# A change to a kernel

A Trainium2 kernel in raw Bass. Each change is traced through the code before it is run; then its result is given, and at the end why.

## The inputs

From the reference program:

~~~python
D_MODEL = 1024
BATCH = 1
SEQ = 256
DEPTH = 1
DEC_BATCH = 8
DEC_SEQ = 1
PAST_LEN = 2048
PAGE_SIZE = 128
D_MIX = D_MODEL
D_GMLP = D_MIX // 2
D_LRU = D_MIX - D_GMLP
GMLP_GROUPS = 4
GMLP_GROUP_DIM = D_GMLP // GMLP_GROUPS
CHUNK = 128
LRU_HEADS = 8
LRU_HEAD_DIM = D_LRU // LRU_HEADS
CONV_W = 4
LRU_C = 8.0
N_EXPERTS = 32
TOP_K = 4
D_FF_EXPERT = D_MODEL
SWIGLU_LIMIT = 7.0
SWIGLU_ALPHA = 1.702
PLE_DIM = 256
EPS = 1e-6
D_IN = 2 * D_GMLP + 2 * D_LRU
kernel_name = "hymba_gmlp_rglru_moe_decode_step"
F32 = jnp.float32
_drawn_inputs = setup_inputs
def setup_inputs(seed: int = 0) -> dict:
    key = jax.random.key(seed)
    ks = iter(jax.random.split(key, 40))
    nrm = lambda shape, s=1.0: jax.random.normal(next(ks), shape, F32) * s
    gain = lambda shape: 1.0 + nrm(shape, 0.05)
    u = jax.random.uniform(next(ks), (DEPTH, D_LRU), F32, 0.9, 0.999)
    s_root = u ** (1.0 / LRU_C)
    lam = jnp.log(s_root) - jnp.log1p(-s_root)
    return {
        "x_prompt": nrm((BATCH, SEQ, D_MODEL)),
        "x_sample": nrm((DEC_BATCH, DEC_SEQ, D_MODEL)),
        "state_conv": nrm((DEPTH, DEC_BATCH, CONV_W - 1, D_LRU)),
        "state_lru": nrm((DEPTH, DEC_BATCH, D_LRU), 0.5),
        "p_prompt": nrm((DEPTH, BATCH, SEQ, PLE_DIM)),
        "p_sample": nrm((DEPTH, DEC_BATCH, DEC_SEQ, PLE_DIM)),
        "g_mix": gain((DEPTH, D_MODEL)),
        "w_in": nrm((DEPTH, D_MODEL, D_IN), D_MODEL ** -0.5),
        "g_v": gain((DEPTH, D_GMLP)),
        "w_s": nrm((DEPTH, GMLP_GROUPS, CHUNK, CHUNK), 0.5 * CHUNK ** -0.5),
        "b_s": 1.0 + nrm((DEPTH, GMLP_GROUPS, CHUNK), 0.1),
        "conv_w": nrm((DEPTH, CONV_W, D_LRU), CONV_W ** -0.5),
        "conv_b": nrm((DEPTH, D_LRU), 0.01),
        "w_a": nrm((DEPTH, LRU_HEADS, LRU_HEAD_DIM, LRU_HEAD_DIM), LRU_HEAD_DIM ** -0.5),
        "b_a": nrm((DEPTH, LRU_HEADS, LRU_HEAD_DIM), 0.01),
        "w_x": nrm((DEPTH, LRU_HEADS, LRU_HEAD_DIM, LRU_HEAD_DIM), LRU_HEAD_DIM ** -0.5),
        "b_x": nrm((DEPTH, LRU_HEADS, LRU_HEAD_DIM), 0.01),
        "lam": lam,
        "g_oa": gain((DEPTH, D_GMLP)),
        "g_ob": gain((DEPTH, D_LRU)),
        "w_out": nrm((DEPTH, D_MIX, D_MODEL), D_MIX ** -0.5),
        "g_ffn": gain((DEPTH, D_MODEL)),
        "w_r": nrm((DEPTH, D_MODEL, N_EXPERTS), D_MODEL ** -0.5),
        "b_r": nrm((DEPTH, N_EXPERTS), 0.01),
        "w1": nrm((DEPTH, N_EXPERTS, D_MODEL, 2 * D_FF_EXPERT), D_MODEL ** -0.5),
        "b1": nrm((DEPTH, N_EXPERTS, 2 * D_FF_EXPERT), 0.01),
        "w2": nrm((DEPTH, N_EXPERTS, D_FF_EXPERT, D_MODEL), D_FF_EXPERT ** -0.5),
        "b2": nrm((DEPTH, N_EXPERTS, D_MODEL), 0.01),
        "g_ple": gain((DEPTH, D_MODEL)),
        "w_pg": nrm((DEPTH, D_MODEL, D_MODEL), D_MODEL ** -0.5),
        "b_pg": nrm((DEPTH, D_MODEL), 0.01),
        "w_pp": nrm((DEPTH, PLE_DIM, D_MODEL), PLE_DIM ** -0.5),
        "g_final": gain((D_MODEL,)),
    }
def setup_inputs(seed=0):
    import zlib
    import numpy as np
    out = dict(_drawn_inputs(seed))
    spreads = {}
    factors = {'b_a': 21.362,
     'b_x': 5.457,
     'b_r': 2.996,
     'b1': 8.0,
     'b2': 8.0,
     'g_ple': 8.0,
     'b_pg': 64.0}
    for name, (base, spread) in spreads.items():
        noise = np.random.default_rng([zlib.crc32(name.encode()), seed]).standard_normal(out[name].shape)
        drawn = base * np.exp(spread * noise) if base else spread * noise
        out[name] = __import__('jax').numpy.asarray(drawn.astype(out[name].dtype))
    for name, factor in factors.items():
        out[name] = (out[name] * factor).astype(out[name].dtype)
    return out
~~~

## The kernel

This version passes the check below. Parts that the changes do not touch are left out, as marked.

~~~python
from contextlib import ExitStack
import concourse.bass as bass
from concourse import mybir
ALU = mybir.AluOpType
ACT = mybir.ActivationFunctionType
AX = mybir.AxisListType
F32 = mybir.dt.float32
BF16 = mybir.dt.bfloat16
I32 = mybir.dt.int32
P = 128
VECTOR_ROWS = {"g_mix": (0, 8), "g_ffn": (8, 8), "g_ple": (16, 8), "conv_w": (24, 16), "conv_b": (40, 4),
               "lam": (44, 4), "b_a": (48, 4), "b_x": (52, 4), "g_oa": (56, 4), "g_ob": (60, 4)}
N_VECTOR_ROWS = 64
def decode_step(nc, a, out):
    SEQ, D = a["x_prompt"].shape[1:]
    NS = a["x_sample"].shape[0]
    DL = a["state_lru"].shape[2]
    NE, FF2 = a["w1"].shape[1], a["w1"].shape[3]
    FF = FF2 // 2
    PLE = a["w_pp"].shape[1]
    TAPS = a["conv_w"].shape[1]
    HEADS, HD = a["w_a"].shape[1], a["w_a"].shape[2]
    GROUPS = a["w_s"].shape[1]
    EPS = 1e-6
    LRU_C = 8.0
    LIMIT, ALPHA = 7.0, 1.702
    TOP_K = 4
    T = SEQ + NS
    TILES = [(t, P) for t in range(SEQ // P)] + [(SEQ // P, NS)]
    NT = len(TILES)
    KD = D // P
    NB = DL // P
    HALF = 512
    assert D == 2 * HALF and FF == D and SEQ == 2 * P and GROUPS == NB and HD * 2 == P
    CAP = 64
    MAX_ROUNDS = -(-T // CAP)
    STEPS = NE * MAX_ROUNDS
    W1_SLOTS, W2_SLOTS = KD, FF // P // 2
    SLOTS = W1_SLOTS + W2_SLOTS
    MIX_ORDER, MIX_BANKS = (0, 2, 1), (0, 2, 4)
    GATE_ORDER, GATE_BANKS = (0, 2, 1), (0, 2, 4)
    TURN_BANKS = ((4, 5, 6, 7, 2, 3, 0, 1), (5, 6, 7, 0, 1, 4, 2, 3))
    ACT_CHUNKS, DVE_CHUNKS = ((1, 3, 5, 7), (4, 5, 7)), ((0, 2, 4, 6), (0, 1, 2, 3, 6))
    LOGIT_BANKS = (5, 6, 7)
    EMBED_BANKS = ((4, 0), (6, 7), (1, 1))
    HN_COUNT = {0: 3, 2: 4, 1: 5}
    PARTS = 3
    with ExitStack() as ctx:
        def sb(name, shape, dt=F32, stack=ctx):
            return stack.enter_context(nc.sbuf_tensor(name, shape, dt))
        def sem(name):
            return ctx.enter_context(nc.semaphore(name))
        bank = [ctx.enter_context(nc.psum_tensor(f"bank{i}", [P, HALF], F32)) for i in range(8)]
        ring = sb("ring", [P, SLOTS, FF2])
        h = sb("h", [P, NT, D])
        hn = sb("hn", [P, NT, D])
        nT = sb("nT", [P, KD, T])
        b1_parts = sb("b1_parts", [P, FF2], BF16)
        ident = sb("ident", [P, P])
        head_sum = sb("head_sum", [P, NB, 2 * NB])
        group_sum = sb("group_sum", [P, GROUPS, GROUPS])
# ... lines 62 to 67 left out
        share = sb("share", [P, NT, STEPS + 1])
        eps_col = sb("eps_col", [P, 1])
        sumsq = sb("sumsq", [P, NT])
        squares = sb("squares", [P, 2])
        rms = sb("rms", [P, NT])
        rstd = sb("rstd", [P, NT])
        n_steps = sb("n_steps", [P, 2], I32)
        y = sb("y", [P, HALF])
        early = ExitStack()
        xpad = sb("xpad", [P, NB, 3 + SEQ + 4 * NS], stack=early)
        conv = sb("conv", [P, NB, SEQ + 4 * NS], stack=early)
        early.close()
        mix = ExitStack()
        NL = NE + TOP_K
        router_words = NT * (2 * NL + 5 * NE + NE // 2 + 8 + 2) + 8 + NT * PLE + PLE // P * T + 280 + 64
        lg = sb("lg", [P, NT, NL], stack=mix)
        top = sb("top", [P, NT, 8], stack=mix)
        left = sb("left", [P, NT, NL], stack=mix)
        picked = sb("picked", [P, NT, NE], stack=mix)
        picked_b = sb("picked_b", [P, NT, NE], BF16, stack=mix)
        ex = sb("ex", [P, NT, NE], stack=mix)
        negmax = sb("negmax", [P, NT], stack=mix)
        exsum = sb("exsum", [P, NT], stack=mix)
        cw = sb("cw", [P, NT, NE], stack=mix)
        lg_raw = sb("lg_raw", [P, NT, NE], stack=mix)
        slot1 = sb("slot1", [P, NT, NE], stack=mix)
        rounds = sb("rounds", [P, 8], stack=mix)
        p_rows = sb("p_rows", [P, NT, PLE], stack=mix)
        pT = sb("pT", [P, PLE // P, T], stack=mix)
        sb("rest_of_early", [P, 280], stack=mix)
        yb = sb("yb", [P, NB, T], stack=mix)
        ya = sb("ya", [P, NB, T], stack=mix)
        xc = sb("xc", [P, NB, T], stack=mix)
        ug = sb("ug", [P, NB, T], stack=mix)
        rg = sb("rg", [P, NB, T], stack=mix)
        ig = sb("ig", [P, NB, T], stack=mix)
        decay = sb("decay", [P, NB, T], stack=mix)
        th = sb("th", [P, NB, T], stack=mix)
        vt = sb("vt", [P, NT, DL], stack=mix)
# ... lines 107 to 112 left out
        sums = sb("sums", [2 * NB, T], stack=mix)
        past = sb("past", [32, DL], stack=mix)
        pastT = sb("pastT", [P, NB, 32], stack=mix)
        wab = sb("wab", [P, NB, P], stack=mix)
        wxb = sb("wxb", [P, NB, P], stack=mix)
# ... lines 118 to 120 left out
        lamt = sb("lamt", [P, 8, NB], stack=mix)
        wr = sb("wr", [P, KD, NE], stack=mix)
        br_row = sb("br_row", [P, NE], stack=mix)
        mix.close()
        moe = ExitStack()
        sb("under_router", [P, router_words], stack=moe)
        split1 = ExitStack()
        rest1 = sb("rest1", [P, D], stack=split1)
# ... lines 129 to 165 left out
        past_in = sem("past_in")
# ... lines 167 to 186 left out
        turned = sem("turned")
        vecT_ready = sem("vecT_ready")
        pastT_ready = sem("pastT_ready")
# ... lines 190 to 234 left out
        logits_made = sem("logits_made")
        logits_taken = sem("logits_taken")
# ... lines 237 to 279 left out
        def vcol(name, k):
            return vecT[:, VECTOR_ROWS[name][0] + k:VECTOR_ROWS[name][0] + k + 1]
        def halves(n):
            return slice(n * HALF, (n + 1) * HALF)
        block = ctx.enter_context(nc.Block())
        @block.sync
        def _(sp):
            def load(dst, src, s, single_elements=False):
                sp.dma_start(dst, src, allow_slow_non_contiguous=single_elements).then_inc(s, 16)
            def load_w_in(g, k0, k1, s):
                c = (2, 1, 3, 0)[g]
                load(w_in[g][:, k0:k1, :],
                     a["w_in"][0].rearrange("(k p) n -> p k n", p=P)[:, k0:k1, c * DL:(c + 1) * DL], s)
# ... lines 293 to 329 left out
            def load_slot(j, e):
                if j < W1_SLOTS:
                    src = a["w1"][0][bass.ds(e, 1)][:, j * P:(j + 1) * P, :].rearrange("e p n -> p (e n)")
                    sp.dma_start(ring[:, j, :], src).then_inc(slot_in[j], 16)
                else:
                    m = j - W1_SLOTS
                    src = a["w2"][0][bass.ds(e, 1)][:, 2 * m * P:(2 * m + 2) * P, :].rearrange(
                        "e (q p) n -> p (e q) n", p=P)
                    sp.dma_start(ring[:, j, :].rearrange("p (q n) -> p q n", q=2), src).then_inc(slot_in[j], 16)
# ... lines 339 to 388 left out
        def _(pool):
            pool_count = [0]
            def link(ins):
                pool_count[0] += 1
                ins.then_inc(pool_done, 1)
                pool.wait_ge(pool_done, pool_count[0])
# ... lines 395 to 400 left out
            pool.iota(slot_no[:], pattern=[[0, 2], [1, CAP]], base=0, channel_multiplier=0,
                      allow_small_or_imprecise_dtypes=True).then_inc(consts, 1)
            pool.wait_ge(ws_in, 16)
            for g in range(GROUPS):
# ... lines 405 to 421 left out
        def _(act):
            count = [0]
            def link(ins):
                count[0] += 1
                ins.then_inc(act_done, 1)
                act.wait_ge(act_done, count[0])
            def square_rows(t, rows, junk):
                link(act.activation(junk[0:rows, :], h[0:rows, t, :], ACT.Square, accum_out=sumsq[0:rows, t:t + 1]))
            def root_means(first=0, last=NT, step=1):
                tiles = slice(first, last, step)
                act.activation(rms[:, tiles], sumsq[:, tiles], ACT.Sqrt, bias=eps_col[:], scale=1.0 / D
                               ).then_inc(rms_ready, 1)
            def take_nT(stage, gain, banks):
                for k in ACT_CHUNKS[stage]:
                    act.wait_ge(rows_turned, stage * KD + k + 1)
                    act.activation(nT[:, k, :], bank[banks[k]][:, 0:T], ACT.Identity,
                                   scale=vcol(gain, k)).then_inc(nT_act, 1)
# ... lines 439 to 458 left out
            act.wait_ge(lam_abs_ready, 1)
            act.activation(lamt[:, 2, :], lamt[:, 1, :], ACT.Exp, scale=-1.0).then_inc(lam_exp_ready, 1)
            act.wait_ge(turned, 3)
            act.activation(wsT[:].rearrange("p g t -> p (g t)"), bank[7][:], ACT.Copy).then_inc(wsT_ready, 1)
            def take_gelu(dst, group, blocks):
                for blk in blocks:
                    act.wait_ge(z_made, group * NB + blk + 1)
                    act.activation(dst[:, blk, :], bank[blk][:, 0:T], ACT.Gelu_apprx_tanh).then_inc(z_taken, 2)
            def take_gate(dst, bias, first):
                for blk in range(NB):
                    act.wait_ge(gates_made, first + blk + 1)
                    act.activation(dst[:, blk, :], bank[4 + blk][:, 0:T], ACT.Sigmoid, bias=vcol(bias, blk)
                                   ).then_inc(gates_taken, 1)
# ... lines 472 to 485 left out
            act.activation(th[:], th[:], ACT.Sqrt).then_inc(mult_ready, 1)
            for t, rows in TILES:
                act.wait_ge(v_turned, t + 1)
                act.activation(vt[0:rows, t, :], bank[4 + t][0:rows, :], ACT.Square).then_inc(vsq_ready, 1)
            take_gelu(yb, 2, (1, 2))
            act.wait_ge(vss_ready, NT)
            act.activation(vss[:], vss[:], ACT.Sqrt, bias=eps_col[:], scale=1.0 / P).then_inc(vrms_ready, 1)
            take_gelu(yb, 2, (3,))
            act.wait_ge(news_turned, 1)
            act.activation(news_rows[:], bank[7][0:36, :], ACT.Copy).then_inc(news_taken, 1)
            take_gelu(ug, 3, (0,))
            act.wait_ge(ybss_made, 1)
            act.activation(sums[:], bank[7][0:2 * NB, 0:T], ACT.Sqrt, bias=eps_col[0:2 * NB, :], scale=1.0 / HD
                           ).then_inc(ybrms_ready, 1)
            take_gelu(ug, 3, (1, 2, 3))
            act.wait_ge(yass_made, 1)
            act.activation(sums[0:GROUPS, :], bank[4][0:GROUPS, 0:T], ACT.Sqrt, bias=eps_col[0:GROUPS, :],
                           scale=1.0 / P).then_inc(yarms_ready, 1)
            for k in range(PLE // P):
                act.wait_ge(p_turned, k + 1)
                act.activation(pT[:, k, :], bank[2 + k][:, 0:T], ACT.Copy).then_inc(pT_ready, 1)
            act.wait_ge(stored, 16 * 6)
            for i, t in enumerate(MIX_ORDER[:2]):
                act.wait_ge(h_added, i + 1)
                square_rows(t, TILES[t][1], junk1)
            root_means(0, NT, 2)
            def high_part(t, rows):
                act.wait_ge(hn_ready, HN_COUNT[t])
                act.activation(x_parts[0:rows, 0, t, :] if t < 2 else xs_parts[0:rows, :], hn[0:rows, t, :], ACT.Copy
                               ).then_inc(parts_h if t < 2 else xs_h, 1)
            def middle_part(t):
                act.wait_ge(parts_r, t + 1)
                act.activation(x_parts[:, 1, t, :], rest[t][:], ACT.Copy).then_inc(parts_h, 1)
            act.wait_ge(moe_zeroed, 1)
            high_part(0, P)
            act.wait_ge(h_added, NT)
            square_rows(1, P, junk1)
            root_means(1, 2)
            take_nT(1, "g_ffn", TURN_BANKS[1])
            middle_part(0)
            high_part(1, P)
            act.wait_ge(negmax_ready, 1)
            for t in range(NT):
                act.activation(ex[:, t, :], lg[:, t, 0:NE], ACT.Exp, bias=negmax[:, t:t + 1]).then_inc(ex_ready, 1)
            high_part(2, NS)
            middle_part(1)
            act.wait_ge(xs_low_ready, 1)
            act.activation(xs_mid[:], hn[0:NS, 2, :], ACT.Copy).then_inc(xs_h, 1)
            act.wait_ge(xs_h, 2)
            act.activation(xs_parts[32:32 + NS, :], xs_mid[:], ACT.Copy).then_inc(xs_h, 1)
            act.wait_ge(wpick_turned, 1)
# ... lines 537 to 555 left out
            for t in range(2):
                act.wait_ge(tail_turned, 2 * t + 2)
                for c in range(4):
                    act.activation(nT[:, 4 + c, t * P:(t + 1) * P], bank[3 + 4 * t][:, c * P:(c + 1) * P],
                                   ACT.Identity, scale=vcol("g_ple", 4 + c)).then_inc(tail_nT_act, 1)
            for t, rows in TILES:
                act.wait_ge(h_added, n * (2 * NT) + NT + 2 * t + 2)
                square_rows(t, rows, y_out[:, t, :])
            root_means()
            for i, t in enumerate(GATE_ORDER):
                rows = TILES[t][1]
                for m in range(2):
                    act.wait_ge(plebias_ready, 2 * i + m + 1)
# ... lines 569 to 579 left out
        def _(dve):
            count = [0]
            def link(ins):
                count[0] += 1
                ins.then_inc(dve_done, 1)
                dve.wait_ge(dve_done, count[0])
            dve.memset(eps_col[:], EPS).then_inc(zeroed, 1)
            dve.memset(sumsq[:], 1.0).then_inc(zeroed, 1)
            dve.memset(wab[:], 0.0).then_inc(zeroed, 1)
# ... lines 589 to 606 left out
            link(dve.memset(share[:], 0.0))
            dve.wait_ge(turned, 1)
            dve.tensor_copy(vecT[:], bank[0][:, 0:N_VECTOR_ROWS]).then_inc(vecT_ready, 1)
            def norm_rows(tiles):
                for t in tiles:
                    rows = TILES[t][1]
                    dve.tensor_scalar(hn[0:rows, t, :], h[0:rows, t, :], rstd[0:rows, t:t + 1], None, ALU.mult
                                      ).then_inc(hn_ready, 1)
            def take_nT(stage, gain, banks):
                for k in DVE_CHUNKS[stage]:
                    dve.wait_ge(rows_turned, stage * KD + k + 1)
                    dve.tensor_scalar(nT[:, k, :], bank[banks[k]][:, 0:T], vcol(gain, k), None, ALU.mult
                                      ).then_inc(nT_dve, 1)
            dve.wait_ge(rms_ready, 1)
            dve.reciprocal(rstd[:], rms[:]).then_inc(rstd_ready, 1)
            dve.wait_ge(rstd_ready, 1)
            norm_rows((0, 2))
            dve.wait_ge(vecT_ready, 1)
            take_nT(0, "g_mix", TURN_BANKS[0])
            dve.wait_ge(turned, 2)
            dve.tensor_copy(pastT[:].rearrange("p b r -> p (b r)"), bank[1][:, 0:NB * 32]).then_inc(pastT_ready, 1)
            dve.wait_ge(pastT_ready, 1)
            sam = xpad[:, :, 3 + SEQ:].rearrange("p b (s k) -> p b s k", k=4)
            for blk in range(NB):
                link(dve.tensor_copy(sam[:, blk, :, 0:3],
                                     pastT[:, blk, 0:3 * NS].rearrange("p (s k) -> p s k", k=3)))
            L = [lamt[:, j, :] for j in range(8)]
            lam = vecT[:, VECTOR_ROWS["lam"][0]:VECTOR_ROWS["lam"][0] + NB]
            link(dve.tensor_scalar(L[0], lam, -1.0, None, ALU.mult))
            link(dve.tensor_tensor(L[1], lam, L[0], ALU.max))
# ... lines 637 to 666 left out
            dve.tensor_scalar(L[7], L[5], -LRU_C, None, ALU.mult).then_inc(decay_ready, 1)
            dve.wait_ge(bs_in, 48)
            dve.wait_ge(consts, 1)
            for g in range(GROUPS):
                dve.tensor_scalar(w00_diag[0:NS, g, :], ident[0:NS, 0:NS], w00[0:NS, g:g + 1], None, ALU.mult)
            dve.tensor_copy(head_back.rearrange("p (j d) -> p j d", j=2 * NB),
                            ident[0:2 * NB, 0:2 * NB].unsqueeze(2).to_broadcast([2 * NB, 2 * NB, HD]))
            dve.tensor_scalar(bs_rows[:, SEQ:T], ones_b[0:GROUPS, 0:NS], bs_rows[:, 0:1], None, ALU.mult
                              ).then_inc(bs_ready, 1)
            for r in range(MAX_ROUNDS):
                for q in range(PARTS):
                    dve.tensor_copy(expert_pick[NE * q:NE * (q + 1), r * NE:(r + 1) * NE], ident[0:NE, 0:NE])
            link(dve.memset(expert_pick[0:PARTS * NE, STEPS:STEPS + 1], 0.0))
            dve.wait_ge(gates_taken, 2 * NB)
            dve.tensor_tensor(ig[:], ig[:], xc[:], ALU.mult)
            dve.wait_ge(lru_act, NB)
            a2 = conv[:, :, 0:T]
            link(dve.tensor_tensor(a2, decay[:], decay[:], ALU.mult))
            dve.wait_ge(lru_act, 2 * NB)
# ... lines 686 to 690 left out
            for blk in range(NB):
                dve.tensor_tensor_scan(rg[:, blk, 0:SEQ], decay[:, blk, 0:SEQ], ig[:, blk, 0:SEQ], 0.0,
                                       ALU.mult, ALU.add)
            link(dve.tensor_tensor(rg[:, :, SEQ:T], decay[:, :, SEQ:T], pastT[:, :, 3 * NS:4 * NS], ALU.mult))
            link(dve.tensor_tensor(rg[:, :, SEQ:T], rg[:, :, SEQ:T], ig[:, :, SEQ:T], ALU.add))
            for t, rows in TILES:
                dve.wait_ge(vsq_ready, t + 1)
                dve.tensor_reduce(vss[0:rows, t, :], vt[0:rows, t, :].rearrange("p (g d) -> p g d", g=GROUPS),
# ... lines 699 to 705 left out
            link(dve.reciprocal(vss[:], vss[:]))
            for t, rows in TILES:
                for g in range(GROUPS):
                    cols = slice(g * P, (g + 1) * P)
# ... lines 710 to 718 left out
            for blk in range(NB):
                dve.wait_ge(ybrstd_made, blk + 1)
                dve.scalar_tensor_tensor(out=yb[:, blk, :], in0=yb[:, blk, :], scalar=vcol("g_ob", blk),
                                         in1=bank[4 + blk][:, 0:T], op0=ALU.mult, op1=ALU.mult).then_inc(yb_ready, 1)
            for g in range(GROUPS):
                dve.wait_ge(s_made, g + 1)
                dve.wait_ge(z_taken, 2 * (3 * NB + g + 1))
                link(dve.tensor_tensor(ya[:, g, :], bank[4 + g][:, 0:T], ug[:, g, :], ALU.mult))
                dve.tensor_tensor(xc[:, g, :], ya[:, g, :], ya[:, g, :], ALU.mult).then_inc(yasq_ready, 1)
            dve.memset(lg[:], 0.0)
            link(dve.memset(lg_raw[:], 0.0))
            link(dve.memset(lg[:, :, NE:NL], 3.0e38))
            dve.wait_ge(yarms_ready, 1)
            dve.reciprocal(sums[0:GROUPS, :], sums[0:GROUPS, :]).then_inc(yarstd_ready, 1)
            for g in range(GROUPS):
                dve.wait_ge(yarstd_made, g + 1)
                dve.scalar_tensor_tensor(out=ya[:, g, :], in0=ya[:, g, :], scalar=vcol("g_oa", g),
                                         in1=bank[4 + g][:, 0:T], op0=ALU.mult, op1=ALU.mult).then_inc(ya_ready, 1)
            dve.memset(xs_parts[:], 0.0).then_inc(moe_zeroed, 1)
            dve.memset(wpick[:], 0.0)
            for i, t in enumerate(MIX_ORDER):
                if i == 2:
                    dve.wait_ge(rms_ready, 2)
                    link(dve.reciprocal(rstd[:, 0:NT:2], rms[:, 0:NT:2]))
                    dve.wait_ge(b1_ready, 1)
                    norm_rows((0, 2))
                dve.wait_ge(mixed_made, i + 1)
                if t < 2:
# ... lines 747 to 752 left out
                            r0 = 32 * (2 * q + m)
                            ins = dve.tensor_tensor(h[0:NS, 2, halves(m)], bank[MIX_BANKS[t]][r0:r0 + NS, :],
                                                    h[0:NS, 2, halves(m)], ALU.add)
                            if q == 0:
                                link(ins)
                ins.then_inc(h_added, 1)
            take_nT(1, "g_ffn", TURN_BANKS[1])
            dve.wait_ge(rms_ready, 3)
            link(dve.reciprocal(rstd[:, 1:2], rms[:, 1:2]))
            dve.wait_ge(logits_made, 1)
            dve.wait_ge(router_in, 32)
            for t, rows in TILES:
                ins = dve.scalar_tensor_tensor(out=lg[0:rows, t, 0:NE], in0=bank[LOGIT_BANKS[t]][0:rows, 0:NE],
                                               scalar=rstd[0:rows, t:t + 1], in1=br_row[0:rows, :], op0=ALU.mult,
                                               op1=ALU.add)
            link(ins)
            for t in range(NT):
                link(dve.max(top[:, t, :], lg[:, t, :]))
            dve.tensor_scalar(negmax[:], top[:, :, TOP_K], -1.0, None, ALU.mult).then_inc(negmax_ready, 1)
            for t in range(NT):
                link(dve.match_replace(left[:, t, :], top[:, t, :], lg[:, t, :], -3.0e38))
            link(dve.tensor_tensor(picked[:], left[:, :, 0:NE], lg[:, :, 0:NE], ALU.is_lt))
            dve.tensor_copy(picked_b[:], picked[:]).then_inc(picked_ready, 1)
            norm_rows((1,))
            dve.wait_ge(ex_ready, NT)
            link(dve.tensor_tensor(cw[:], ex[:], picked[:], ALU.mult))
            link(dve.tensor_reduce(exsum[:], cw[:], AX.X, ALU.add))
            link(dve.reciprocal(exsum[:], exsum[:]))
            for t in range(NT):
                ins = dve.tensor_scalar(cw[:, t, :], cw[:, t, :], exsum[:, t:t + 1], None, ALU.mult)
            link(ins)
            dve.wait_ge(xs_h, 1)
            dve.tensor_tensor(hn[0:NS, 2, :], hn[0:NS, 2, :], xs_parts[0:NS, :], ALU.subtract
# ... lines 786 to 795 left out
            def make_places(r):
                cols = slice(r * NE, (r + 1) * NE)
                shift = -1.0 - CAP * r
                for q in range(PARTS):
                    dve.tensor_scalar(pos[32 * q:32 * q + NS, 2, cols], slot1[0:NS, 2, :], shift, None, ALU.add)
                dve.tensor_copy(share[:, 0:2, cols], cw[:, 0:2, :])
                dve.tensor_copy(share[0:NS, 2, cols], cw[0:NS, 2, :])
                link(dve.tensor_scalar(pos[:, 0:2, cols], slot1[:, 0:2, :], shift, None, ALU.add))
            def make_pick(step):
                for t, rows in ((0, P), (1, P), (2, PARTS * 32)):
                    ins = dve.tensor_scalar(pick[0:rows, t, :], slot_no[0:rows, 0:CAP],
                                            pos[0:rows, t, bass.ds(step, 1)], None, ALU.is_equal)
                ins.then_inc(pick_ready, 1)
            def make_b1_pick(step):
                dve.tensor_scalar(b1_pick[0:PARTS * NE, :], ones_b[0:PARTS * NE, 0:CAP],
                                  expert_pick[0:PARTS * NE, bass.ds(step, 1)], None, ALU.mult
                                  ).then_inc(b1_pick_ready, 1)
            def make_xgT(step):
                dve.wait_ge(gathered, step + 1)
                dve.tensor_tensor(xgT[:], bank[3][:].rearrange("p (k s) -> p k s", k=KD),
                                  g_ffn_wide, ALU.mult).then_inc(xgT_ready, 1)
# ... lines 817 to 837 left out
            def add_tile(t, rows, first_bank, products, added):
                dve.wait_ge(spread, products)
                dve.wait_ge(h_added, added)
                for m in range(2):
                    src = bank[first_bank + m]
                    dve.tensor_tensor(h[0:rows, t, halves(m)], src[0:rows, :], h[0:rows, t, halves(m)], ALU.add
                                      ).then_inc(h_added, 1)
            def add_samples(first_bank, products, added):
                dve.wait_ge(spread, products)
                dve.wait_ge(h_added, added)
                for m in range(2):
                    dve.tensor_tensor(h[0:NS, 2, halves(m)], bank[first_bank][32 * m:32 * m + NS, :],
                                      h[0:NS, 2, halves(m)], ALU.add).then_inc(h_added, 1)
# ... lines 851 to 902 left out
            for i, t in enumerate(GATE_ORDER):
# ... lines 904 to 926 left out
                dve.wait_ge(rms_ready, 4 + i + 1)
                link(dve.reciprocal(rstd[0:rows, t:t + 1], rms[0:rows, t:t + 1]))
                for m in range(2):
                    dve.scalar_tensor_tensor(out=y_out[0:rows, t, halves(m)], in0=h[0:rows, t, halves(m)],
# ... lines 931 to 933 left out
        def _(pe):
            def turn(src, stage, k, tiles):
                for t in tiles:
                    rows = TILES[t][1]
                    ins = pe.transpose(bank[TURN_BANKS[stage][k]][:, t * P:t * P + rows],
                                       src[0:rows, t, k * P:(k + 1) * P], ident[0:rows, 0:rows])
                return ins
            def wait_nT(stage, k):
                if k in ACT_CHUNKS[stage]:
                    pe.wait_ge(nT_act, len(ACT_CHUNKS[0]) * stage + ACT_CHUNKS[stage].index(k) + 1)
                else:
                    pe.wait_ge(nT_dve, len(DVE_CHUNKS[0]) * stage + DVE_CHUNKS[stage].index(k) + 1)
            pe.wait_ge(consts, 1)
            pe.wait_ge(vec_in, 16 * len(VECTOR_ROWS))
            pe.transpose(bank[0][:, 0:N_VECTOR_ROWS], vrows[:], ident[0:N_VECTOR_ROWS, 0:N_VECTOR_ROWS]
                         ).then_inc(turned, 1)
            pe.wait_ge(hn_ready, 2)
            for k in range(4):
                turn(hn, 0, k, (0, 2))
            pe.wait_ge(hn_act, 1)
            pe.wait_ge(vecT_ready, 1)
            for k in range(KD):
                turn(hn, 0, k, (1,) if k < 4 else range(NT)).then_inc(rows_turned, 1)
            pe.wait_ge(past_in, 32)
            wait_nT(0, TURN_BANKS[0].index(1))
            for blk in range(NB):
                ins = pe.transpose(bank[1][:, blk * 32:(blk + 1) * 32], past[:, blk * P:(blk + 1) * P],
                                   ident[0:32, 0:32])
            ins.then_inc(turned, 1)
            def project(b):
                g, blk = b // NB, b % NB
                if b >= 4:
                    pe.wait_ge(z_taken, 2 * (b - 3))
                elif b == 1:
                    pe.wait_ge(pastT_ready, 1)
                if b < 4:
                    wait_nT(0, TURN_BANKS[0].index(b))
                for k in range(KD):
                    if blk == 0 and k % (KD // 2) == 0 and k // (KD // 2) < len(win_in[g]):
                        pe.wait_ge(win_in[g][k // (KD // 2)], 16)
                    wait_nT(0, k)
                    ins = pe.matmul(bank[b % 4][:, 0:T], w_in[g][:, k, blk * P:(blk + 1) * P], nT[:, k, :],
                                    start=(k == 0), stop=(k == KD - 1))
                ins.then_inc(z_made, 1)
            def gates(w, first):
                for blk in range(NB):
                    pe.wait_ge(xc_ready, blk + 1)
                    if first:
                        pe.wait_ge(gates_taken, blk + 1)
                    elif blk == NB - 1:
                        pe.wait_ge(wsT_ready, 1)
                    pe.matmul(bank[4 + blk][:, 0:T], w[:, blk, :], xc[:, blk, :], start=True, stop=True
                              ).then_inc(gates_made, 1)
            for b in range(NB):
                project(b)
            pe.wait_ge(consts, 3 + GROUPS)
            for g in range(GROUPS):
                ins = pe.transpose(bank[7][:, g * P:(g + 1) * P], ws[:, g, :], ident[:])
            ins.then_inc(turned, 1)
            project(NB)
            project(NB + 1)
            pe.wait_ge(gates_in, 64)
            gates(wab, 0)
            project(NB + 2)
            project(NB + 3)
            gates(wxb, NB)
            project(2 * NB)
            pe.wait_ge(z_taken, 2 * 2 * NB)
            pe.wait_ge(gates_taken, 2 * NB)
            for t, rows in TILES:
                for g in range(GROUPS):
                    ins = pe.transpose(bank[4 + t][0:rows, g * P:(g + 1) * P], ya[:, g, t * P:t * P + rows], ident[:])
                ins.then_inc(v_turned, 1)
            project(2 * NB + 1)
            project(2 * NB + 2)
            project(2 * NB + 3)
            pe.wait_ge(news_ready, 1)
            for blk in range(NB):
                ins = pe.transpose(bank[7][0:36, blk * P:(blk + 1) * P], news[:, blk, :], ident[:])
            ins.then_inc(news_turned, 1)
            project(3 * NB)
            project(3 * NB + 1)
            pe.wait_ge(ybsq_ready, 1)
            pe.wait_ge(news_taken, 1)
# ... lines 1018 to 1020 left out
            ins.then_inc(ybss_made, 1)
            project(3 * NB + 2)
            pe.wait_ge(ybrstd_ready, 1)
            pe.wait_ge(vt_ready, NT)
            for blk in range(NB):
                pe.matmul(bank[4 + blk][:, 0:T],
                          head_back[:, blk * P:(blk + 1) * P], sums[:], start=True, stop=True).then_inc(ybrstd_made, 1)
            project(3 * NB + 3)
            pe.wait_ge(bs_ready, 1)
            for g in range(GROUPS):
                cols = slice(g * P, (g + 1) * P)
                s = bank[4 + g]
                pe.wait_ge(yb_ready, g + 1)
                pe.matmul(s[:, 0:T], ident[0:GROUPS, g:g + 1].to_broadcast([GROUPS, P]), bs_rows[:], start=True,
                          stop=False, skip_group_check=True)
                for t in range(2):
                    pe.matmul(s[:, t * P:(t + 1) * P], vt[:, t, cols], wsT[:, g, :], start=False, stop=False,
                              skip_group_check=True)
                pe.matmul(s[:, SEQ:T], vt[0:NS, 2, cols], w00_diag[0:NS, g, :], start=False, stop=True,
                          skip_group_check=True).then_inc(s_made, 1)
            def mixed(t, k, first, last):
                src = ya[:, k, :] if k < NB else yb[:, k - NB, :]
                for m in range(2):
                    ins = pe.matmul(bank[MIX_BANKS[t] + m][:], src[:, t * P:(t + 1) * P], w_out[:, k, halves(m)],
                                    start=first, stop=last)
                return ins
            def small_tile(dst, lhs, w, chunks):
                for c in range(chunks // 2):
                    for q in range(2):
                        for m in range(2):
                            k = q * (chunks // 2) + c
                            r0 = 32 * (2 * q + m)
                            ins = pe.matmul(dst[r0:r0 + NS, :], lhs(k), w[:, k, halves(m)], start=(c == 0),
                                            stop=(c == chunks // 2 - 1), skip_group_check=True)
                return ins
            pe.wait_ge(wout_in, 16)
            pe.wait_ge(z_taken, 2 * (3 * NB + 2))
            mixed(0, NB, True, False)
            mixed(0, NB + 1, False, False)
            mixed(0, NB + 2, False, False)
            pe.wait_ge(yasq_ready, GROUPS)
            for g in range(GROUPS):
                ins = pe.matmul(bank[4][0:GROUPS, 0:T], group_sum[:, g, :], xc[:, g, :], start=(g == 0),
                                stop=(g == GROUPS - 1))
            ins.then_inc(yass_made, 1)
            mixed(0, NB + 3, False, False)
            pe.wait_ge(yarstd_ready, 1)
            for g in range(GROUPS):
                pe.matmul(bank[4 + g][:, 0:T], ident[0:GROUPS, g:g + 1].to_broadcast([GROUPS, P]),
                          sums[0:GROUPS, :], start=True, stop=True).then_inc(yarstd_made, 1)
            pe.wait_ge(z_taken, 8 * NB)
            pe.wait_ge(p_in, 32)
            for k in range(PLE // P):
                for t, rows in TILES:
                    ins = pe.transpose(bank[2 + k][:, t * P:t * P + rows], p_rows[0:rows, t, k * P:(k + 1) * P],
                                       ident[0:rows, 0:rows])
                ins.then_inc(p_turned, 1)
            for g in range(2):
                pe.wait_ge(ya_ready, g + 1)
                mixed(0, g, False, False)
            pe.wait_ge(pT_ready, PLE // P)
            for blk in range(NB):
                mixed(1, NB + blk, blk == 0, False)
            for g in range(2, GROUPS):
                pe.wait_ge(ya_ready, g + 1)
                ins = mixed(0, g, False, g == GROUPS - 1)
            ins.then_inc(mixed_made, 1)
            small_tile(bank[MIX_BANKS[2]], lambda k: (ya[:, k, :] if k < NB else yb[:, k - NB, :])[:, SEQ:T], w_out,
                       KD).then_inc(mixed_made, 1)
            for g in range(GROUPS):
                ins = mixed(1, g, False, g == GROUPS - 1)
            ins.then_inc(mixed_made, 1)
            pe.wait_ge(h_added, 2)
            for k in range(6):
                turn(h, 1, k, MIX_ORDER[:2])
            pe.wait_ge(h_added, NT)
            for k in range(KD):
                turn(h, 1, k, MIX_ORDER[2:] if k < 6 else MIX_ORDER).then_inc(rows_turned, 1)
            pe.wait_ge(router_in, 32)
            for k in range(KD):
                wait_nT(1, k)
                if k == 0:
                    for b in LOGIT_BANKS:
                        wait_nT(1, TURN_BANKS[1].index(b))
                for t, rows in TILES:
                    ins = pe.matmul(bank[LOGIT_BANKS[t]][0:rows, 0:NE], nT[:, k, t * P:t * P + rows], wr[:, k, :],
                                    start=(k == 0), stop=(k == KD - 1))
            ins.then_inc(logits_made, 1)
            pe.wait_ge(wpp_in, 16)
            def embed(t):
                for k in range(PLE // P):
                    for m in range(2):
                        ins = pe.matmul(bank[EMBED_BANKS[t][m]][:], pT[:, k, t * P:(t + 1) * P], w_pp[:, k, halves(m)],
                                        start=(k == 0), stop=(k == PLE // P - 1))
                ins.then_inc(pw_made, 1)
            wait_nT(1, KD - 1)
# ... lines 1117 to 1119 left out
            pe.wait_ge(consts, 2)
            for t, rows in TILES:
                for s in range(t + 1):
                    rows_s = TILES[s][1]
                    lhs = before_b if s == t else ones_b
                    pe.matmul(bank[2][0:rows, t * NE:(t + 1) * NE], lhs[0:rows_s, 0:rows], picked_b[0:rows_s, s, :],
                              start=(s == 0), stop=(s == t), skip_group_check=True)
            for s, rows_s in TILES:
                ins = pe.matmul(bank[2][:, 3 * NE:4 * NE], ones_b[0:rows_s, :], picked_b[0:rows_s, s, :], start=(s == 0),
                                stop=(s == NT - 1), skip_group_check=True)
            ins.then_inc(places_made, 1)
            embed(1)
            pe.wait_ge(wpick_ready, 1)
            for t, rows in TILES:
                ins = pe.transpose(bank[5][:, t * P:t * P + rows], wpick[0:rows, t, :], ident[0:rows, 0:rows])
            ins.then_inc(wpick_turned, 1)
            for k in range(PLE // P):
                for m in range(2):
                    ins = pe.matmul(bank[EMBED_BANKS[2][m]][32 * m:32 * m + NS, :], pT[:, k, SEQ:T], w_pp[:, k, halves(m)],
                                    start=(k == 0), stop=(k == PLE // P - 1), skip_group_check=True)
            ins.then_inc(pw_made, 1)
            def gather(step, added=None):
                pe.wait_ge(pick_ready, step + 1)
                for k in range(KD):
                    cols = slice(k * P, (k + 1) * P)
                    dst = bank[3][:, k * CAP:(k + 1) * CAP]
                    for t in range(2):
                        for q in range(PARTS):
                            pe.matmul(dst, x_parts[:, q, t, cols], pick[:, t, :], start=(t == 0 and q == 0),
                                      stop=False, skip_group_check=True)
                    if k == KD - 1 and added is not None:
                        pe.wait_ge(h_added, added)
# ... lines 1152 to 1154 left out
            def scatter(t, rows, first_bank):
                for m in range(2):
                    r = slice(CAP * m, CAP * (m + 1))
                    ins = pe.matmul(bank[first_bank + m][0:rows, :], wpickT[r, t * P:t * P + rows], y[r, :],
                                    start=True, stop=True)
                ins.then_inc(spread, 1)
            def scatter_samples(first_bank):
                for m in range(2):
                    r = slice(CAP * m, CAP * (m + 1))
                    ins = pe.matmul(bank[first_bank][32 * m:32 * m + NS, :], wpickT[r, SEQ:T], y[r, :],
                                    start=True, stop=True)
                ins.then_inc(spread, 1)
# ... lines 1167 to 1229 left out
            def turn_four(t, half, dst):
                for c in range(4):
                    k = 4 * half + c
                    ins = pe.transpose(dst[:, c * P:(c + 1) * P], h[:, t, k * P:(k + 1) * P], ident[:])
                ins.then_inc(tail_turned, 1)
# ... lines 1235 to 1259 left out
            pe.wait_ge(tail_nT_act, 2 * 4)
            small_tile(bank[GATE_BANKS[2]], lambda k: nT[:, k, SEQ:T], w_pg, KD).then_inc(plegate_made, 2)
            for m in range(2):
                for k in range(KD):
# ... lines 1264 to 1266 left out
_INS = ["x_prompt", "x_sample", "state_conv", "state_lru", "p_prompt", "p_sample", "g_mix", "w_in", "g_v", "w_s",
        "b_s", "conv_w", "conv_b", "w_a", "b_a", "w_x", "b_x", "lam", "g_oa", "g_ob", "w_out", "g_ffn", "w_r",
        "b_r", "w1", "b1", "w2", "b2", "g_ple", "w_pg", "b_pg", "w_pp", "g_final"]
def kernel(**inputs):
# ... lines 1271 to 1274 left out
    arrays, ins, outs = {}, {}, {}
    for name in _INS:
        x = np.ascontiguousarray(inputs[name])
        arrays[f"in_{name}"] = x
        ins[name] = nc.dram_tensor(f"in_{name}", x.shape, mybir.dt.from_np(x.dtype), kind="ExternalInput").ap()
    depth, samples, past, lru = inputs["state_conv"].shape
# ... lines 1281 to 1293 left out
    for name, shape in shapes.items():
        outs[name] = nc.dram_tensor(f"out_{name}", shape, F32, kind="ExternalOutput").ap()
# ... lines 1296 to 1299 left out
~~~

## The check

Each version is built for the chip and then run in the instruction-level simulator with its race detector on. The run must end, and the outputs must be finite and agree with the reference within bounds. A version can fail by a data race, a semaphore race, a deadlock, NaN or inf, wrong values, a read of memory that it has not written, or a refusal by the build. The simulator fills memory that was never written with NaN and refuses most reads of bytes that still belong to an earlier tile.

## Change 1, to the kernel above

~~~diff
--- before.py
+++ after.py
@@ -39,9 +39,8 @@
     SLOTS = W1_SLOTS + W2_SLOTS
     MIX_ORDER, MIX_BANKS = (0, 2, 1), (0, 2, 4)
     GATE_ORDER, GATE_BANKS = (0, 2, 1), (0, 2, 4)
-    TURN_BANKS = ((4, 5, 6, 7, 2, 3, 0, 1), (5, 6, 7, 0, 1, 4, 2, 3))
+    TURN_BANKS = ((0, 4, 5, 6, 7, 2, 3, 1), (5, 6, 7, 0, 1, 4, 2, 3))
     ACT_CHUNKS, DVE_CHUNKS = ((1, 3, 5, 7), (4, 5, 7)), ((0, 2, 4, 6), (0, 1, 2, 3, 6))
-    LOGIT_BANKS = (5, 6, 7)
     EMBED_BANKS = ((4, 0), (6, 7), (1, 1))
     HN_COUNT = {0: 3, 2: 4, 1: 5}
     PARTS = 3
@@ -79,7 +78,7 @@
         early.close()
         mix = ExitStack()
         NL = NE + TOP_K
-        router_words = NT * (2 * NL + 5 * NE + NE // 2 + 8 + 2) + 8 + NT * PLE + PLE // P * T + 280 + 64
+        router_words = NT * (2 * NL + 4 * NE + NE // 2 + 8 + 2) + 8 + T + NE + NT * PLE + PLE // P * T + 160 + 64
         lg = sb("lg", [P, NT, NL], stack=mix)
         top = sb("top", [P, NT, 8], stack=mix)
         left = sb("left", [P, NT, NL], stack=mix)
@@ -89,12 +88,13 @@
         negmax = sb("negmax", [P, NT], stack=mix)
         exsum = sb("exsum", [P, NT], stack=mix)
         cw = sb("cw", [P, NT, NE], stack=mix)
-        lg_raw = sb("lg_raw", [P, NT, NE], stack=mix)
+        partial = sb("partial", [P, T], stack=mix)
+        fold = sb("fold", [P, NE], stack=mix)
         slot1 = sb("slot1", [P, NT, NE], stack=mix)
         rounds = sb("rounds", [P, 8], stack=mix)
         p_rows = sb("p_rows", [P, NT, PLE], stack=mix)
         pT = sb("pT", [P, PLE // P, T], stack=mix)
-        sb("rest_of_early", [P, 280], stack=mix)
+        sb("rest_of_early", [P, 160], stack=mix)
         yb = sb("yb", [P, NB, T], stack=mix)
         ya = sb("ya", [P, NB, T], stack=mix)
         xc = sb("xc", [P, NB, T], stack=mix)
@@ -524,6 +524,7 @@
             take_nT(1, "g_ffn", TURN_BANKS[1])
             middle_part(0)
             high_part(1, P)
+            link(act.activation(rms[0:1, 0:1], eps_col[0:1, :], ACT.Exp))
             act.wait_ge(negmax_ready, 1)
             for t in range(NT):
                 act.activation(ex[:, t, :], lg[:, t, 0:NE], ACT.Exp, bias=negmax[:, t:t + 1]).then_inc(ex_ready, 1)
@@ -624,7 +625,7 @@
             dve.wait_ge(vecT_ready, 1)
             take_nT(0, "g_mix", TURN_BANKS[0])
             dve.wait_ge(turned, 2)
-            dve.tensor_copy(pastT[:].rearrange("p b r -> p (b r)"), bank[1][:, 0:NB * 32]).then_inc(pastT_ready, 1)
+            dve.tensor_copy(pastT[:].rearrange("p b r -> p (b r)"), bank[4][:, 0:NB * 32]).then_inc(pastT_ready, 1)
             dve.wait_ge(pastT_ready, 1)
             sam = xpad[:, :, 3 + SEQ:].rearrange("p b (s k) -> p b s k", k=4)
             for blk in range(NB):
@@ -725,8 +726,9 @@
                 dve.wait_ge(z_taken, 2 * (3 * NB + g + 1))
                 link(dve.tensor_tensor(ya[:, g, :], bank[4 + g][:, 0:T], ug[:, g, :], ALU.mult))
                 dve.tensor_tensor(xc[:, g, :], ya[:, g, :], ya[:, g, :], ALU.mult).then_inc(yasq_ready, 1)
-            dve.memset(lg[:], 0.0)
-            link(dve.memset(lg_raw[:], 0.0))
+            for q in range(P // NE):
+                dve.tensor_copy(fold[NE * q:NE * (q + 1), :], ident[0:NE, 0:NE])
+            link(dve.memset(lg[:], 0.0))
             link(dve.memset(lg[:, :, NE:NL], 3.0e38))
             dve.wait_ge(yarms_ready, 1)
             dve.reciprocal(sums[0:GROUPS, :], sums[0:GROUPS, :]).then_inc(yarstd_ready, 1)
@@ -759,10 +761,13 @@
             take_nT(1, "g_ffn", TURN_BANKS[1])
             dve.wait_ge(rms_ready, 3)
             link(dve.reciprocal(rstd[:, 1:2], rms[:, 1:2]))
+            norm_rows((1,))
             dve.wait_ge(logits_made, 1)
+            dve.tensor_copy(partial[:], bank[5][:, 0:T]).then_inc(logits_taken, 1)
+            dve.wait_ge(logits_made, 2)
             dve.wait_ge(router_in, 32)
             for t, rows in TILES:
-                ins = dve.scalar_tensor_tensor(out=lg[0:rows, t, 0:NE], in0=bank[LOGIT_BANKS[t]][0:rows, 0:NE],
+                ins = dve.scalar_tensor_tensor(out=lg[0:rows, t, 0:NE], in0=bank[6][0:rows, t * NE:(t + 1) * NE],
                                                scalar=rstd[0:rows, t:t + 1], in1=br_row[0:rows, :], op0=ALU.mult,
                                                op1=ALU.add)
             link(ins)
@@ -773,7 +778,6 @@
                 link(dve.match_replace(left[:, t, :], top[:, t, :], lg[:, t, :], -3.0e38))
             link(dve.tensor_tensor(picked[:], left[:, :, 0:NE], lg[:, :, 0:NE], ALU.is_lt))
             dve.tensor_copy(picked_b[:], picked[:]).then_inc(picked_ready, 1)
-            norm_rows((1,))
             dve.wait_ge(ex_ready, NT)
             link(dve.tensor_tensor(cw[:], ex[:], picked[:], ALU.mult))
             link(dve.tensor_reduce(exsum[:], cw[:], AX.X, ALU.add))
@@ -954,18 +958,10 @@
             pe.wait_ge(vecT_ready, 1)
             for k in range(KD):
                 turn(hn, 0, k, (1,) if k < 4 else range(NT)).then_inc(rows_turned, 1)
-            pe.wait_ge(past_in, 32)
-            wait_nT(0, TURN_BANKS[0].index(1))
-            for blk in range(NB):
-                ins = pe.transpose(bank[1][:, blk * 32:(blk + 1) * 32], past[:, blk * P:(blk + 1) * P],
-                                   ident[0:32, 0:32])
-            ins.then_inc(turned, 1)
             def project(b):
                 g, blk = b // NB, b % NB
                 if b >= 4:
                     pe.wait_ge(z_taken, 2 * (b - 3))
-                elif b == 1:
-                    pe.wait_ge(pastT_ready, 1)
                 if b < 4:
                     wait_nT(0, TURN_BANKS[0].index(b))
                 for k in range(KD):
@@ -976,6 +972,8 @@
                                     start=(k == 0), stop=(k == KD - 1))
                 ins.then_inc(z_made, 1)
             def gates(w, first):
+                if first == 0:
+                    pe.wait_ge(pastT_ready, 1)
                 for blk in range(NB):
                     pe.wait_ge(xc_ready, blk + 1)
                     if first:
@@ -984,7 +982,14 @@
                         pe.wait_ge(wsT_ready, 1)
                     pe.matmul(bank[4 + blk][:, 0:T], w[:, blk, :], xc[:, blk, :], start=True, stop=True
                               ).then_inc(gates_made, 1)
-            for b in range(NB):
+            project(0)
+            pe.wait_ge(past_in, 32)
+            wait_nT(0, TURN_BANKS[0].index(4))
+            for blk in range(NB):
+                ins = pe.transpose(bank[4][:, blk * 32:(blk + 1) * 32], past[:, blk * P:(blk + 1) * P],
+                                   ident[0:32, 0:32])
+            ins.then_inc(turned, 1)
+            for b in range(1, NB):
                 project(b)
             pe.wait_ge(consts, 3 + GROUPS)
             for g in range(GROUPS):
@@ -1057,12 +1062,12 @@
             pe.wait_ge(z_taken, 2 * (3 * NB + 2))
             mixed(0, NB, True, False)
             mixed(0, NB + 1, False, False)
-            mixed(0, NB + 2, False, False)
             pe.wait_ge(yasq_ready, GROUPS)
             for g in range(GROUPS):
                 ins = pe.matmul(bank[4][0:GROUPS, 0:T], group_sum[:, g, :], xc[:, g, :], start=(g == 0),
                                 stop=(g == GROUPS - 1))
             ins.then_inc(yass_made, 1)
+            mixed(0, NB + 2, False, False)
             mixed(0, NB + 3, False, False)
             pe.wait_ge(yarstd_ready, 1)
             for g in range(GROUPS):
@@ -1097,14 +1102,18 @@
             for k in range(KD):
                 turn(h, 1, k, MIX_ORDER[2:] if k < 6 else MIX_ORDER).then_inc(rows_turned, 1)
             pe.wait_ge(router_in, 32)
+            wait_nT(1, TURN_BANKS[1].index(5))
             for k in range(KD):
                 wait_nT(1, k)
-                if k == 0:
-                    for b in LOGIT_BANKS:
-                        wait_nT(1, TURN_BANKS[1].index(b))
-                for t, rows in TILES:
-                    ins = pe.matmul(bank[LOGIT_BANKS[t]][0:rows, 0:NE], nT[:, k, t * P:t * P + rows], wr[:, k, :],
-                                    start=(k == 0), stop=(k == KD - 1))
+                q = k % 4
+                ins = pe.matmul(bank[5][NE * q:NE * (q + 1), 0:T], wr[:, k, :], nT[:, k, :], start=(k < 4),
+                                stop=(k >= 4), skip_group_check=True)
+            ins.then_inc(logits_made, 1)
+            pe.wait_ge(logits_taken, 1)
+            wait_nT(1, TURN_BANKS[1].index(6))
+            for t, rows in TILES:
+                ins = pe.matmul(bank[6][0:rows, t * NE:(t + 1) * NE], partial[:, t * P:t * P + rows], fold[:],
+                                start=True, stop=True, skip_group_check=True)
             ins.then_inc(logits_made, 1)
             pe.wait_ge(wpp_in, 16)
             def embed(t):
~~~

### Trace

1. The diff in order, without judgement:
 - TURN_BANKS[0] becomes (0,4,5,6,7,2,3,1), and LOGIT_BANKS goes.
 - router_words changes. lg_raw becomes partial [P,264] and fold [P,32]. The filler goes from 280 to 160.
 - ACT: one linked Exp into rms[0:1,0:1].
 - DVE: pastT is read from bank 4. Four fold copies replace the lg_raw memset. norm_rows((1,)) moves up. partial is copied from bank 5, then logits are read from bank 6.
 - PE: the past transposes move to bank 4 after project(0). The pastT_ready wait moves from b == 1 to gates(first == 0). mixed(0, NB+2) moves later. Logits run in four quadrants of bank 5 and fold into bank 6.

2. Does turn k=0 overwrite bank 0 before vecT is copied out? `turn(hn, 0, k, (0, 2))` now writes bank 0 ahead of `pe.wait_ge(vecT_ready, 1)`. PE first needs hn_ready 2. HN_COUNT starts at 3, so the first two counts are the DVE's norm_rows((0, 2)). On the DVE, `tensor_copy(vecT[:], bank[0]...)` comes before the reciprocal and both norm_rows. The Trainium skill's PSUM page calls the VectorE queue strict FIFO, and the DVE runs each operation's pipeline out before the next. hn_ready 2 therefore follows the copy.

3. Stage 0 banks: k 0..7 use 0,4,5,6,7,2,3,1. ACT takes k=1,3,5,7 (banks 4,6,2,1). DVE takes k=0,2,4,6 (banks 0,5,7,3). project(0) waits for index(0)=0, and its loop waits for all eight chunks. After it every turn bank is free, bank 7 for ws included. project(1) to project(3) wait for indices 7, 5 and 6, already met.

4. Past in bank 4: the writer waits for index(4)=1. The last transpose makes turned 2, and DVE copies bank[4][:, 0:128]. The next bank 4 writer is gates(wab, 0), which waits for pastT_ready. Between them PE writes only banks 1, 2, 3, 7, 0 and 1. turned still counts vec 1, past 2, ws 3.

5. Can the later turned 2 form a cycle? DVE reaches `wait_ge(turned, 2)` after its take_nT. project(0) needs nT_act 4, nT_dve 4 and win_in[0]. Both takers come before ACT's lam_abs_ready wait and DVE's turned wait, and project(0..3) need no z_taken. The load issue lines are left out. No printed line gives a cycle.

6. Overlay, in words, by the sizes alone. Early: xpad 4*291=1164 and conv 4*288=1152, ending at 2316. Mix up to lg_raw's place: 108+24+108+96+48+96+3+3+96=582. New, by the sizes alone: partial 582..846, fold ..878, slot1 ..974, rounds ..982, p_rows ..1750, pT ..2278, filler ..2438. yb starts past 2316. router_words: 3*(72+128+16+10)+8+264+32+768+528+160+64=2502, which is 2438+64. The old pair was 2358 and 2422. Both stacks move by 80 words (320 bytes), so the offset between mix and moe buffers holds. The space total cannot be formed from the printed lines.

7. Moved bytes over early buffers: by the sizes alone, p_rows was 782..1550 and is 982..1750. It still touches conv, now also the first words of block 2. conv's last form, a2, is written whole (`link(dve.tensor_tensor(a2, ...))`), and the old range already held block 0, so a load wait after a2's use covers block 2. The load's wait is left out. fold lies over xpad blocks 2 and 3. It is written after s_made, which follows news_ready and all xc_ready waits on PE.

8. fold: the copies start at partitions 0, 32, 64, 96 with one SBUF input, giving fold[32q+e, e]=1. Its first PE read follows logits_taken, incremented by a later DVE instruction, after `link(dve.memset(lg[:], 0.0))`. lg's second memset is still behind a link, and the DVE link total is unchanged.

9. First logits pass: k=0 writes bank[5][0:32, 0:264], k=3 writes [96:128], and k=4..7 add in the same quadrants with start False. The PSUM page puts the cleared region at one bank by the quadrants written, so k=1's start leaves quadrant 0's bits alone. K=128, M=32, N=264 fits a bank. Bank 5 held chunk 0, and index(5)=0 is waited for. All 128 rows by 264 columns are written before `partial` is copied.

10. Second pass: out[row, e] = sum over p of partial[p, row]*fold[p, e], the sum of four quadrants, each holding chunks k and k+4. That is the full D sum. Bank 6 held chunk 1, awaited by index(6). Do three starts in quadrant 0 of bank 6 destroy earlier columns? They clear bits, not data, and each group is one matmul. DVE waits for logits_made 2 and reads [0:rows, 32t:32t+32], all written; the t=2 rows are 8. in0 is the only PSUM tensor.

11. Signals: PE waits for logits_taken 1 after logits_made 1, and DVE issues that copy without needing count 2. Nothing printed before it on DVE depends on the second pass. Later, embed(1) reuses banks 6 and 7, after PE has used picked_b, which DVE made after reading bank 6. The picked_ready wait is in left-out lines. wpick's transposes reach bank 5 after wpick_ready.

12. Exp into rms[0:1,0:1]: could DVE still be reading rms? ACT reaches it after high_part(1), which needs hn_ready 5. Both DVE reciprocals of rms finish before norm_rows((1,)) gives count 5. The later root_means() rewrites every column. Input 1e-6 gives 1, finite. Whether a left-out line waits on an absolute act_done value is not visible.

13. norm_rows((1,)) moved: it reads rstd column 1 after the link. ACT's square of tile 1 into junk1 ended before rms_ready 3. The count order 3, 4, 5 stands. New effect: high_part(1) may write x_parts[:, 0, 1, :], and rest[1] may be written, while PE still reads wr and DVE br_row. rest1 lies over yb and the first words of ya, last read by mixed() and small_tile before h_added NT. wr lies above word 14382. x_parts' address is left out. Its neighbours [0,0] and [1,0] could already be written before logits, which makes a clash unlikely though not excluded.

14. mixed(0, NB+2) writes banks 0 and 1, and the yass matmul writes bank 4. All four yb_ready waits came earlier in s_made's loop. The group in banks 0 and 1 still opens with k=NB and closes with g=3.

15. No fault is found. The riskiest new access is turn k=0 into bank 0, closed by `pe.wait_ge(hn_ready, 2)` behind the vecT copy. What remains is x_parts' unseen address against wr and the unformed space total. The forecast is a pass; failing that, a data race.

Verdict before the run: it passes the check (chance of passing: 82 in 100).

### Result

The version passed the check.

## Why change 1 passed

A near version read memory that it had not written, or went out of bounds:

~~~text
RuntimeError: Attempt to read data for sbuf tensor xpad (id: 28) accessed memory that's potentially conflicting with
  - fold (line 49, 
~~~

From that version to this one:

~~~diff
--- before.py
+++ after.py
@@ -675,6 +675,4 @@
             dve.tensor_scalar(bs_rows[:, SEQ:T], ones_b[0:GROUPS, 0:NS], bs_rows[:, 0:1], None, ALU.mult
                               ).then_inc(bs_ready, 1)
-            for q in range(P // NE):
-                dve.tensor_copy(fold[NE * q:NE * (q + 1), :], ident[0:NE, 0:NE])
             for r in range(MAX_ROUNDS):
                 for q in range(PARTS):
@@ -729,4 +727,6 @@
                 link(dve.tensor_tensor(ya[:, g, :], bank[4 + g][:, 0:T], ug[:, g, :], ALU.mult))
                 dve.tensor_tensor(xc[:, g, :], ya[:, g, :], ya[:, g, :], ALU.mult).then_inc(yasq_ready, 1)
+            for q in range(P // NE):
+                dve.tensor_copy(fold[NE * q:NE * (q + 1), :], ident[0:NE, 0:NE])
             link(dve.memset(lg[:], 0.0))
             link(dve.memset(lg[:, :, NE:NL], 3.0e38))
~~~

The easiest place to break is `fold`. Counting the printed buffers, it falls below word 1164 of the overlay, and `xpad` (4*291 = 1164 words) lies under it, since `early.close()` frees those bytes for the `mix` buffers.

In the near version the four `fold` copies stood right after `bs_ready`, ahead of `dve.wait_ge(gates_taken, 2 * NB)`. The message reports a read of `xpad` that met bytes belonging to `fold`. The rule comes from the check, which refuses most reads of bytes that belong to another tensor: here `fold` may take bytes of `xpad` only after their last read. The message is cut before it names the reader; it is likely the code that builds `news`, which is left out.

Here the copies follow the loop with `dve.wait_ge(s_made, g + 1)`. PE makes `s_made` only after `pe.wait_ge(news_ready, 1)`, so everything before `news_ready` has ended.

The other new accesses hold too. Turn k=0 into bank 0 waits for `pe.wait_ge(hn_ready, 2)`, which follows the `vecT` copy. The `past` transposes in bank 4 are kept from `gates(wab, 0)` by `pastT_ready`. The quadrant starts in bank 5 clear bits only in their own quadrants, by the Trainium skill's PSUM page, and all 128 rows are written before `partial` is copied.

On a chip. No chip run of this version is shown, and a pass in the simulator leaves that open.

The trace in hindsight. The forecast was right. Step 7 decided it: it put `fold` over `xpad` and closed it with `s_made` behind `news_ready`, though it named no reader of `xpad`. Step 15 ranked bank 0 as the riskiest, not this overlay.

Step 2, "the DVE runs each operation's pipeline out before the next": false as a general rule. The Trainium skill's VectorE page says a next operation that is not held starts earlier. The in-order queue and the `rstd_ready` wait carry the order.

Step 12, "Both DVE reciprocals of rms": three precede `norm_rows((1,))`, counting `dve.reciprocal(rstd[:], rms[:])`.

The pass settles, for the simulator, the `x_parts` address, the space total and the `act_done` count. Steps 5, 7, 11, 12 and 13 leaned on left-out lines.

To carry over. When a new buffer is laid over bytes of a freed one, compute its word range and check that its first write waits on something later than the last read of the old buffer, even if the new values could be made earlier.
